# A change to a kernel

A Trainium2 kernel in raw Bass. Each change is traced through the code before it is run; then its result is given, and at the end why.

## The inputs

From the reference program:

~~~python
D_MODEL = 1024
BATCH = 1
SEQ = 256
DEPTH = 1
D_MIX = D_MODEL
ATTN_WIDTH = D_MIX // 2
CONV_WIDTH = D_MIX - ATTN_WIDTH
N_HEADS = 8
HEAD_DIM = ATTN_WIDTH // N_HEADS
CONV_KERNEL = 31
MOBA_BLOCK = 256
MOBA_TOPK = 3
Q_CHUNK = 64
ROPE_THETA = 10000.0
D_FF = -(-8 * D_MODEL // (3 * 256)) * 256
EPS = 1e-6
D_IN = 3 * ATTN_WIDTH + 2 * CONV_WIDTH
DEPTH_2 = 2
CHUNK = 64
Q_BLOCK = 128
N_MIXERS = 2
N_HEADS_2 = 16
HEAD_DIM_2 = 64
D_ATT = N_HEADS_2 * HEAD_DIM_2
SSM_GROUP = 16
D_SSM = D_MODEL
N_GROUPS = D_SSM // SSM_GROUP
STATE = 64
_FF_RAW = -(-8 * D_MODEL // 3)
D_FF_2 = -(-_FF_RAW // 256) * 256
N_FOX = (DEPTH_2 + 1) // 2
N_S5 = DEPTH_2 // 2
DT_MIN = 1e-3
DT_MAX = 1e-1
_drawn_inputs = setup_inputs
def setup_inputs(seed=0):
    out = dict(first_inputs(seed))
    for name, value in second_inputs(seed + 1).items():
        if name != "x":
            out[name + "_2"] = value
    return out
def setup_inputs(seed=0):
    import zlib
    import numpy as np
    out = dict(_drawn_inputs(seed))
    spreads = {}
    factors = {'norm1_g': 3.243,
     'glu_b': 3.31,
     'q_norm_g': 8.0,
     'k_norm_g': 8.0,
     'conv_ln_g': 3.288,
     'conv_ln_b': 3.356,
     'norm2_g': 2.704,
     'fox_q_gain_2': 4.9,
     'fox_k_gain_2': 4.862,
     's5_lam_re_2': 200.0,
     'mix_post_gain_2': 12.055,
     'ffn_pre_gain_2': 7.476,
     'ffn_post_gain_2': 42.208,
     's5_log_dt_2': 54.784,
     's5_lam_im_2': 50.032,
     's5_b_re_2': 64.0,
     's5_b_im_2': 64.0,
     's5_c_re_2': 64.0,
     's5_c_im_2': 64.0}
    for name, (base, spread) in spreads.items():
        noise = np.random.default_rng([zlib.crc32(name.encode()), seed]).standard_normal(out[name].shape)
        drawn = base * np.exp(spread * noise) if base else spread * noise
        out[name] = jnp.asarray(drawn.astype(out[name].dtype))
    for name, factor in factors.items():
        out[name] = (out[name] * factor).astype(out[name].dtype)
    return out
~~~

## The kernel

This version passes the check below. Parts that the changes do not touch are left out, as marked.

~~~python
import math
from contextlib import ExitStack
import numpy as np
import concourse.bass as bass
from concourse import mybir
F32 = mybir.dt.float32
F32R = mybir.dt.float32r
BF16 = mybir.dt.bfloat16
ACT = mybir.ActivationFunctionType
ALU = mybir.AluOpType
AX = mybir.AxisListType
P = 128
TOK = 256
RT = TOK // P
D = 1024
KT = D // P
DFF = 2816
FT = DFF // P
FP = FT // 2
# ... lines 20 to 30 left out
ROWS_LOW, ROWS_HIGH = (0, 1, 2, 3), (4, 5, 6, 7)
# ... lines 32 to 36 left out
T = 8
# ... lines 38 to 40 left out
UNIT = 2048
# ... lines 42 to 46 left out
class Program:
    def __init__(self, nc, ctx, io):
        self.nc, self.ctx, self.io = nc, ctx, io
        self.sems = {}
        self.plan_units()
# ... lines 52 to 58 stand in the diff
        "squares": (("n1", "f1", "fp", "pm0", "f2", "pf0", "s", "pm1", "f3", "pf1"),
                    {"n1": 2, "f1": 2, "fp": 2, "pm0": 4, "f2": 2, "pf0": 4, "s": 2, "pm1": 4, "f3": 2, "pf1": 4}),
        "scale": (("pf0", "pf1"), 1), "first_var": (("pm0", "pf0", "pm1", "pf1"), RT), "second": (("o1", "f1", "o2", "f2", "o3", "f3"), 1),
        "head_sums": (("q", "k", "ln", "blk0", "blk1", "blk2", "blk3"), 1),
# ... lines 63 to 74 left out
    def resolve(self, name):
        stage, _, kind = name.partition("_")
        stages, count = self.KINDS.get(kind, ((), 0))
        if stage not in stages:
            return name, 0
# ... lines 80 to 86 stand in the diff
        shared, _ = self.resolve(name)
        if shared not in self.sems:
            self.sems[shared] = self.ctx.enter_context(self.nc.semaphore(shared))
        return self.sems[shared]
    def past(self, name, value):
        return self.sem(name), self.resolve(name)[1] + value
# ... lines 93 to 96 left out
    def plan_units(self):
        io = self.io
        self.units = []
        self.first = {}
# ... lines 101 to 112 left out
        def k_pairs(name, w, n):
            self.first[name] = len(self.units)
            for i in range(n):
                v = w[i * 256:(i + 1) * 256, :].rearrange("(k p) c -> p k c", p=P)
                parts = 2 if name[2:] == ".down" and i < 2 else 1
                cols = [slice(1024 // parts * j, 1024 // parts * (j + 1)) for j in range(parts)]
# ... lines 119 to 143 left out
        for n, parts in enumerate(self.units):
            self.landed_at.append(16 * len(parts) + (self.landed_at[n - RAW] if n >= RAW else 0))
    def place(self):
        nc, ctx = self.nc, self.ctx
        end = nc.sbuf_usable_end
# ... lines 149 to 157 left out
        self.where = {}
        self.x = fixed("x_res", [P, RT, D], F32)
        self.nat = fixed("nat", [P, RT, D], F32)
        self.actH = fixed("actH", [P, KT, TOK], F32R)
        self.actL = fixed("actL", [P, KT, TOK], F32R)
# ... lines 163 to 165 left out
        self.gb = [fixed(f"postgain{i}", [P, D], F32) for i in range(2)]
        self.ident = fixed("ident", [P, P], F32)
# ... lines 168 to 170 left out
        self.identb = fixed("identb", [P, P], BF16)
# ... lines 172 to 176 left out
        self.halfpi = fixed("halfpi", [P, 1], F32)
# ... lines 178 to 187 left out
        self.nmax, self.rsum, self.rinv = (fixed(n, [P, RT, H2], F32) for n in ("nmax", "rsum", "rinv"))
        R0 = cur
# ... lines 190 to 230 left out
        self.qt, self.kt1 = pen("qt1", [HD, H1, TOK]), pen("kt1", [HD, H1, TOK])
# ... lines 232 to 238 left out
        self.diag = at("diag", [P, 2 * P], F32, self.where["p1"])
# ... lines 240 to 244 left out
        self.sg = pen("sg", [P, 2 * TOK])
# ... lines 246 to 262 left out
        self.Uall = pen("Uall", [P, 16, 4, NCH])
# ... lines 264 to 267 left out
        self.uT = self.nat[:].rearrange("p h (t j c) -> p h t j c", t=T, j=4)
        self.sgT, self.yoT = (at(n, [P, KT, TOK], F32, R0 + 8192 * i) for i, n in enumerate(("sgT", "yoT")))
        self.yoH, self.yoL = (at(n, [P, KT, TOK], F32R, R0 + 8192 * i) for i, n in ((2, "yoH"), (3, "yoL")))
        self.ygT = at("ygT", [P, KT, TOK], F32, self.where["ST"])
# ... lines 272 to 274 left out
        self.Vc = at("Vc", [P, 16, P], F32, self.where["actH"])
        self.Vs = at("Vs", [P, 16, P], F32, self.where["actL"])
# ... lines 277 to 280 left out
        self.ps = ctx.enter_context(nc.psum_tensor("ps", [P, 8, 512], F32))
        dr = lambda n, s: nc.dram_tensor(n, s, F32, kind="Internal").ap()
        self.Rd, self.Od = dr("R_dram", [P, NG, P]), dr("O_dram", [P, NG, P])
        self.Kd = dr("K_dram", [P, NBLK, 2 * P])
        self.Td = dr("T_dram", [P, NG, P])
        self.wrawlow = at("wrawlow", [P, RAW, UNIT], F32R, self.where["wraw"])
        early = {n: at(f"early_{n}", [P, UNIT], F32R, o) for n, o in (
            ("gain", self.where["postgain0"]), ("nat", self.where["nat"]), ("c", R0 + 36864), ("a", R0 + 49152),
            ("b", R0 + 57344), ("d", self.where["Uall"]), ("qt", self.where["qt1"]),
            ("act", self.where["actL"]))}
        self.junk1 = at("junk1", [P, D], F32, self.where["qn"])
        self.junkp = at("junkp", [P, D], F32, self.where["sg"])
        f = self.first
        self.early = {}
        for name, i, buf in (("f1.up", 0, "gain"), ("f1.up", 1, "nat"), ("fox", 0, "gain"), ("fox", 1, "nat"),
                             ("o2", 2, "c"), ("o2", 3, "d"), ("f2.up", 0, "a"), ("f2.up", 1, "b"),
                             ("f2.down", FT // 2 - 1, "d"), ("s", 0, "a"), ("o1", 2, "qt"),
                             ("o3", 2, "c"), ("o3", 3, "d"), ("f3.up", 0, "a"), ("f3.up", 1, "b"),
                             ("f3.down", FT // 2 - 1, "d")):
            self.early[f[name] + i] = early[buf]
        self.early_low = {f["s"]: early["b"], f["f2.down"] + FT // 2 - 1: early["act"]}
        self.free_at, last = [], {}
        for n in range(len(self.units)):
            place = n % RING if n not in self.early else None
            self.free_at.append(last.get(place, 0) if place is not None else 0)
            if place is not None:
# ... lines 307 to 309 left out
        self.hi_done, self.lo_done, self.used = s("hi_done"), s("lo_done"), s("unit_used")
    def high_of(self, n):
        return self.early[n][:] if n in self.early else self.whi[:, n % RING, :]
    def low_of(self, n):
        if n in self.early_low:
            return self.early_low[n][:]
        return self.wrawlow[:, n % RAW, :] if n in self.early else self.wlo[:, n % RING, :]
# ... lines 317 to 319 left out
    def load_unit(self, sp, n0, parts, it=0):
# ... lines 321 to 325 left out
        for cols, view in parts:
            sp.dma_start(dst[:, :, cols], view).then_inc(self.landed[n0 % RAW], 16)
    def load_table_half(self, sp, h):
        slots = self.wraw[:, 2 - 2 * h:4 - 2 * h, :].rearrange("p s (j w) -> p (s j) w", j=2)
        half = self.Td.rearrange("p (j h q) c -> h p j (q c)", j=4, h=2)[h]
# ... lines 331 to 334 left out
    def split_high(self, act, n0, it=0):
        act.wait_ge(self.landed[n0 % RAW], self.landed_at[n0] + 32 * it)
        if self.free_at[n0]:
            act.wait_ge(self.used, self.free_at[n0] + 4 * it)
        act.activation(self.high_of(n0), self.wraw[:, n0 % RAW, :], ACT.Copy).then_inc(self.hi_done, 1)
    def split_low(self, dve, n0, it=0):
        n = n0 + 4 * it
        dve.wait_ge(self.hi_done, n + 1)
        dve.tensor_tensor(self.low_of(n0), self.wraw[:, n0 % RAW, :],
                          self.high_of(n0).bitcast(F32), ALU.subtract).then_inc(self.lo_done, 1)
# ... lines 345 to 348 left out
    def high_piece(self, act, n, i, count, ready, value):
        cols = slice(i * UNIT // count, (i + 1) * UNIT // count)
        done = self.hi_done if i == count - 1 else self.sem(f"unit{n}_high")
        act.wait_ge(ready, value)
        act.activation(self.whi[:, n, cols], self.wraw[:, n, cols], ACT.Copy).then_inc(done, 1)
    def low_piece(self, dve, n, i, count):
        cols = slice(i * UNIT // count, (i + 1) * UNIT // count)
        done = self.lo_done if i == count - 1 else self.sem(f"unit{n}_low")
        if i == count - 1:
            dve.wait_ge(self.hi_done, n + 1)
        else:
# ... lines 360 to 375 stand in the diff
                pe.matmul(out, wh, self.actL[:, k, :], start=False, stop=False)
                last = pe.matmul(out, wl, self.actH[:, k, :], start=False, stop=(i == KT - 1))
# ... lines 378 to 383 stand in the diff
        elif k == 0:
            pe.wait_ge(self.lo_done, n0 + 4 * it + 1)
        ka = 4 * half + k
        if ready is not None:
            pe.wait_ge(*self.past(ready, ka + 1))
        wh, wl = (t[:, k * 512:(k + 1) * 512] for t in (self.high_of(n0), self.low_of(n0)))
        for r in rows:
            out = self.ps[:, banks[r], :]
            xh, xl = self.actH[:, ka, r * P:(r + 1) * P], self.actL[:, ka, r * P:(r + 1) * P]
# ... lines 393 to 395 left out
        if k == 3 and RT - 1 in rows:
            last.then_inc(self.used, 1)
    def mm_first_rows(self, pe, st, n0, banks, order, between):
        for r, h in order:
            pe.wait_ge(self.lo_done, n0 + h + 1)
            for k in range(4):
                if (r, h, k) in between:
                    between[(r, h, k)]()
                pe.wait_ge(*self.past(st + "_act_ready", self.turn_count(st, r, 4 * h + k) + 1))
# ... lines 405 to 412 left out
        for x, w, st, sp_ in ((h, hi, ka == 0, False), (h, lo, False, False), (l, hi, False, ka == kn - 1)):
# ... lines 414 to 416 left out
    def mm_k_pair(self, pe, n0, base, xh, xl, k0, kn, waits=(), step=1, middle=None, late=None, row_one=None):
        pe.wait_ge(self.lo_done, n0 + 1)
        order = [(k, r) for k in range(2) for r in range(RT)] if row_one is None else \
# ... lines 420 to 432 left out
    def mm_last_rows(self, pe, units, base, xh, xl, kn, ready, name, half=None, end=None):
# ... lines 434 to 455 left out
    def tp_spot(self, kt, banks):
        b, h = banks[kt % len(banks)], kt // len(banks)
        return self.ps[:, b, h * TOK:(h + 1) * TOK]
    def keep_warm(self, pe, bank, count=WARM):
        for _ in range(count):
            pe.matmul(self.ps[:, bank, :].rearrange("p (a b) -> p a b", a=4), self.identb[:],
                      self.identb[:].unsqueeze(1).to_broadcast([P, 4, P]), start=True, stop=True)
    def pe_turn_scaled(self, pe, st, banks):
        def one(kt, r):
            last = pe.matmul(self.tp_spot(kt, banks)[:, r * P:(r + 1) * P], self.x[:, r, kt * P:(kt + 1) * P],
                             self.rdiag[:, r, :], start=True, stop=True)
            if r == RT - 1:
                last.then_inc(self.sem(st + "_transposed"), 1)
        def late(kt):
            pe.wait_ge(*self.past(st + "_act_ready", kt - len(banks) + 1))
            for r in range(RT):
                one(kt, r)
# ... lines 473 to 477 left out
    def pe_turn(self, pe, st, banks, n=KT):
        for r in range(RT):
            pe.wait_ge(*self.past(st + "_nat_ready", r + 1))
        for kt in range(n):
            if kt >= len(banks):
                pe.wait_ge(*self.past(st + "_act_ready", kt - len(banks) + 1))
# ... lines 484 to 486 left out
            last.then_inc(self.sem(st + "_transposed"), 1)
    def turn_count(self, st, r, kt):
        if st in ("f1", "fp"):
# ... lines 490 to 494 left out
    def pe_row_turn(self, pe, st, ready, banks, r, part):
        pe.wait_ge(*self.past(ready, 2 * r + part + 1))
        if r > 0:
            pe.wait_ge(*self.past(st + "_act_ready", self.turn_count(st, 0, 4 * part + 3) + 1))
        for kt in range(4 * part, 4 * part + 4):
            pe.transpose(self.row_spot(banks, r, kt), self.x[:, r, kt * P:(kt + 1) * P], self.ident[:])\
              .then_inc(self.sem(st + "_transposed"), 1)
    def act_row_turn(self, act, st, banks, r, kts, gain):
        for kt in kts:
            act.wait_ge(*self.past(st + "_transposed", KT * r + kt // 4 * 4 + 4))
            if kt % 4 >= 2:
                act.wait_ge(*self.past(st + "_act_ready", self.turn_count(st, r, kt - 2) + 1))
            act.activation(self.actH[:, kt, r * P:(r + 1) * P], self.row_spot(banks, r, kt), ACT.Copy,
                           scale=self.vec[:, gain + kt:gain + kt + 1]).then_inc(self.sem(st + "_high_ready"), 1)
    def dve_row_turn(self, dve, st, banks, r, kts, gain):
        for kt in kts:
            dve.wait_ge(*self.past(st + "_high_ready", self.turn_count(st, r, kt) + 1))
            dve.scalar_tensor_tensor(self.actL[:, kt, r * P:(r + 1) * P], self.row_spot(banks, r, kt),
# ... lines 513 to 543 stand in the diff
                  start=True, stop=True).then_inc(self.sem(st + "_spread"), 1)
    def act_spread(self, act, st, bank):
        act.wait_ge(*self.past(st + "_spread", 1))
        act.activation(self.rdiag[:].rearrange("p r t -> p (r t)"), self.ps[:, bank, 0:TOK], ACT.Copy)\
           .then_inc(self.sem(st + "_spread_out"), 1)
    def act_turn(self, act, st, banks, n=KT, gain=None, between=None):
        for kt in range(n):
            if between and kt in between:
                between[kt]()
            act.wait_ge(*self.past(st + "_transposed", kt + 1))
            g = 1.0 if gain is None else self.vec[:, gain + kt:gain + kt + 1]
            act.activation(self.actH[:, kt, :], self.tp_spot(kt, banks), ACT.Copy, scale=g)\
               .then_inc(self.sem(st + "_high_ready"), 1)
    def dve_turn(self, dve, st, banks, n=KT, gain=None, between=None):
        for kt in range(n):
            if between and kt in between:
                between[kt]()
            dve.wait_ge(*self.past(st + "_high_ready", kt + 1))
            hi = self.actH[:, kt, :].bitcast(F32)
            if gain is None:
                i = dve.tensor_tensor(self.actL[:, kt, :], self.tp_spot(kt, banks), hi, ALU.subtract)
            else:
                i = dve.scalar_tensor_tensor(self.actL[:, kt, :], self.tp_spot(kt, banks),
                                             self.vec[:, gain + kt:gain + kt + 1], hi, ALU.mult, ALU.subtract)
            i.then_inc(self.sem(st + "_act_ready"), 1)
    def act_squares(self, act, st, src, r, *ready):
        act.wait_ge(*ready)
        act.activation(self.nat[:, r, :], src, ACT.Square, accum_out=self.ss[:, r:r + 1])\
           .then_inc(self.sem(st + "_squares"), 1)
    def act_post_square(self, act, st, base, first, used, i):
        r = i // 2
        if st[:2] == "pf" and i == 0:
            act.wait_ge(*self.past(st + "_scale", 1))
        act.wait_ge(*(self.past(first, 1), self.past(st + "_normed", 1), self.past(first[:2] + "_second", 1),
                      (self.used, used))[i])
        if i > 1:
            act.wait_ge(*self.past(st + "_squares", i - 1))
        act.activation((self.sg, self.prod)[i % 2][:], self.ps[:, base + i, :], ACT.Square,
                       scale=self.rx[:, 8 + r:9 + r] if st[:2] == "pf" else D ** -0.5,
                       accum_out=self.ss[:, i:i + 1]).then_inc(self.sem(st + "_squares"), 1)
    def act_pre_square(self, act, st, ready, r, out=None):
        act.wait_ge(*self.past(ready, 2 * r + 2))
# ... lines 586 to 589 left out
    def pool_rstd(self, pool, st, mean_of, ready, cols=None, out=None):
# ... lines 591 to 620 left out
    def dve_postnorm(self, dve, st, base, gain, gain_ready, gain_value, first, turn=None):
        def norm(i):
            h = slice(512 * (i % 2), 512 * (i % 2) + 512)
            t, acc, g = self.nat[:, i // 2, h], self.ps[:, base + i, :], gain[:, h]
            if st[:2] == "pf":
                j = dve.scalar_tensor_tensor(t, acc, self.rx[:, i // 2:i // 2 + 1], g, ALU.mult, ALU.mult)
            else:
                j = dve.tensor_tensor(t, acc, g, ALU.mult)
            j.then_inc(self.sem(st + "_normed"), 1)
        def add(r, c):
            h = slice(512 * c, 512 * c + 512)
            dve.scalar_tensor_tensor(self.x[:, r, h], self.nat[:, r, h], self.rs[:, r:r + 1], self.x[:, r, h],
                                     ALU.mult, ALU.add).then_inc(self.sem(st + "_x_ready"), 1)
        dve.wait_ge(*self.past(gain_ready, gain_value))
        dve.wait_ge(*self.past(first, 1))
        norm(1)
        dve.wait_ge(*self.past(st + "_squares", 1))
        norm(0)
        dve.wait_ge(*self.past(st + "_normed", 2))
        dve.wait_ge(*self.past(st + "_rstd", 1))
        for c in range(2):
            add(0, c)
        dve.wait_ge(*self.past(st + "_squares", 3))
        norm(2)
        if turn:
            turn(0, range(4))
        dve.wait_ge(*self.past(st + "_squares", 4))
        norm(3)
        if turn:
            turn(0, range(4, KT))
        dve.wait_ge(*self.past(st + "_rstd", 2))
        dve.wait_ge(*self.past(st + "_normed", 4))
        for c in range(2):
            add(1, c)
        if turn:
            turn(1, range(KT))
# ... lines 657 to 662 left out
    def pe_gated_turn(self, pe, st, f0, it=0, f_step=0, at_end=False):
# ... lines 664 to 667 left out
        bank = self.turn_bank(f0, at_end)
# ... lines 669 to 674 left out
    def pe_pair(self, pe, st, n0, f0, it=0, f_step=0):
        f = f0 + f_step * it
        banks = self.pair_banks(f0)
# ... lines 678 to 684 left out
    def act_pair(self, act, st, n0, f0, it=0, f_step=0):
        f = f0 + f_step * it
        banks = self.pair_banks(f0)
# ... lines 688 to 699 left out
    def act_gated_high(self, act, st, f0, it=0, f_step=0, at_end=False):
# ... lines 701 to 705 left out
    def dve_pair(self, dve, st, n0, f0, it=0, f_step=0):
# ... lines 707 to 718 left out
    def dve_gated_low(self, dve, st, f0, it=0, f_step=0, at_end=False):
# ... lines 720 to 725 left out
    def over_pairs(self, eng, one, prep=None, start=0):
# ... lines 727 to 735 left out
    def pe_ffn(self, pe, st, turn, prep=False, last_units=1, half=None, end=None):
        n = self.first[st + ".up"]
        if st == "f1":
            self.mm_first_rows(pe, st, n, self.pair_banks(0), UNIT_BY_UNIT,
                               {(0, 0, 2): lambda: turn(1, 0), (0, 1, 2): lambda: turn(1, 1)})
        else:
            self.mm_first_rows(pe, st, n, self.pair_banks(0), ROW_BY_ROW,
                               {(0, 1, 2): lambda: turn(1, 0), (1, 0, 0): lambda: turn(1, 1)})
        if prep:
            self.pe_prep(pe, 4, 0)
        self.over_pairs(pe, lambda dn, f0, it, fs: self.pe_pair(pe, st, n + dn, f0, it, fs),
                        (lambda b0, it, bs: self.pe_prep(pe, 4, b0, it, bs)) if prep else None, start=1)
        n = self.first[st + ".down"]
        count = FT // 2
        for i in range(count - last_units):
            pe.wait_ge(*self.past(st + "_glow", max(i + 1, FP - 1)))
            self.mm_k_pair(pe, n + i, 0, self.gH, self.gL, 2 * i, FT,
                           middle=(lambda: self.pe_gated_turn(pe, st, FP - 1, at_end=True)) if i == 1 else None)
            if prep and i % 2 == 1:
                self.pe_prep(pe, 4, FP + i // 2)
        self.mm_last_rows(pe, [n + i for i in range(count - last_units, count)], 0, self.gH, self.gL, FT,
                          lambda ka: self.past(st + "_glow", FP), st, half, end)
# ... lines 758 to 761 left out
    def act_ffn(self, act, st, prep=False):
# ... lines 763 to 782 left out
    def pool_prep(self, pool, b0, it=0, step=0, parts=(0, 1)):
        b = b0 + step * it
        half = b0 // 2 + it if step else b0 // 2
# ... lines 786 to 809 left out
    def pe_prep(self, pe, a, b0, it=0, step=0):
# ... lines 811 to 825 left out
    def act_prep(self, act, a, b0, it=0, step=0):
        b = b0 + step * it
        half = b0 // 2 + it if step else b0 // 2
# ... lines 829 to 844 left out
    def pe_attention(self, pe, st, heads, qt, kt, v, p, pt, sb, tb, o_at, between=None, ready=None, tail=None):
# ... lines 846 to 906 left out
    def dve_attention(self, dve, st, heads, pt, nmax, sb, tb, between=None, after_max=None):
# ... lines 908 to 925 left out
    def pe_heads(self, pe, st, src, heads, ready, value, banks, first_fill, between=None):
# ... lines 927 to 947 left out
    def head_copy(self, name, f, bank):
        dst, gain = {"keys": (self.kt2, FOXK), "queries": (self.qt2, FOXQ)}[name]
# ... lines 950 to 952 left out
    def act_head_copy(self, act, name, f, bank):
        ready, out, src, gain = self.head_copy(name, f, bank)
        act.wait_ge(*ready)
        act.activation(out, src, ACT.Copy, scale=gain).then_inc(self.sem(name + "_out_a"), 1)
    def dve_head_copy(self, dve, name, f, bank):
        ready, out, src, gain = self.head_copy(name, f, bank)
# ... lines 959 to 970 left out
        self.eng, self.sem, self.n = eng, sem, 0
# ... lines 972 to 975 left out
    def wait(self, n=None):
# ... lines 977 to 1024 left out
Y_ORDER = (0, 2, 4, 6, 1, 3, 5, 7)
# ... lines 1026 to 1042 left out
    for i, part in enumerate((PI_A, PI_B, PI_C)):
# ... lines 1044 to 1093 left out
def s5_power_tables(m):
    up, dn = slice(0, 64), slice(64, 128)
    rev = slice(T - 1, None, -1)
    parts = []
# ... lines 1098 to 1142 left out
N1, N2, MIXPRE, FFNPRE, GLUB, DWB, LNG, LNB, SKIP, FOXQ, FOXK = 0, 8, 16, 32, 48, 56, 60, 64, 68, 76, 77
# ... lines 1144 to 1148 left out
def build(nc, io, out):
    with ExitStack() as ctx:
        m = Program(nc, ctx, io)
        sem, ps, first = m.sem, m.ps, m.first
        nmax, rsum, rinv = m.nmax, m.rsum, m.rinv
# ... lines 1154 to 1156 left out
        def _(sp):
            for r in range(RT):
                sp.dma_start(m.x[:, r, :], X_IN[r * P:(r + 1) * P, :]).then_inc(sem(f"x_in{r}"), 16)
            def ffn(st, wg, wu):
                n = first[st + ".up"]
                def pair(n0, c, it):
                    for h in range(2):
                        cols = bass.ds(c, 256) if it is not None else slice(c, c + 256)
# ... lines 1165 to 1205 left out
        def _(pool):
# ... lines 1207 to 1275 left out
        def _(pe):
            idn = m.ident
            pe.wait_ge(*m.past("consts", 1))
            m.keep_warm(pe, 7, 8)
            late = m.pe_turn_scaled(pe, "n1", (4, 5, 6, 7, 2, 3))
# ... lines 1281 to 1325 left out
            m.pe_attention(pe, "a1", (0, H1), m.qt, m.kt1, m.vn, m.p1, m.pt1, (4, 5), (6, 7),
                           lambda r, h: ps[:, r, h * HD:(h + 1) * HD], conv)
# ... lines 1328 to 1341 stand in the diff
            n = first["o1"]
            ao = (("ao_act_ready", 1),)
            m.mm_k_pair(pe, n, 4, m.actH, m.actL, 0, KT, ao, late=second_sums)
            m.mm_k_pair(pe, n + 1, 4, m.actH, m.actL, 2, KT, (("ao_act_ready", 3),), middle=spread_norm)
# ... lines 1346 to 1356 left out
            def forget_logits():
                pe.wait_ge(*m.past("wf_split", 1))
                pe.wait_ge(*m.past("fp_act_ready", RT * KT))
# ... lines 1360 to 1467 left out
                    forgetting_turned(1)
            f2_turn = lambda r, part: m.pe_row_turn(pe, "f2", "pm0_x_ready", ROWS_LOW, r, part)
# ... lines 1470 to 1481 stand in the diff
                pe.wait_ge(*m.past(f"ut{h}", 4))
                for t in range(T):
                    i = T * h + t
# ... lines 1485 to 1497 left out
            def inputs_in(b):
                pe.wait_ge(*m.past("u_out_a" if b < 2 else "u_out_d", b % 2 + 1))
                for q in range(4 * b, 4 * b + 4):
                    for j in range(4):
                        last = pe.matmul(ps[32 * j:32 * j + 32, 4 + b, (q % 4) * P:(q % 4 + 1) * P],
# ... lines 1503 to 1514 stand in the diff
            def from_inputs(b):
                pe.wait_ge(*m.past("turned_in", b + 1))
                pe.matmul(ps[:, b, :].rearrange("p (a c) -> p a c", a=4), m.identb[:],
# ... lines 1518 to 1523 left out
            def from_states(b):
                parts = ((m.X1, 2 * b + 1), (m.X2, 2 * b + 2))
                for i, (states, ready) in enumerate(parts):
                    pe.wait_ge(*m.past("states", ready))
# ... lines 1528 to 1533 left out
            def turn_outputs(h):
                pe.wait_ge(*m.past("y_out_a", 2 * h + 2))
                for t in range(T):
                    i = T * h + t
                    last = pe.transpose(ps[:, 4 + i // 4, (i % 4) * P:(i % 4 + 1) * P],
                                        m.Ysb[:, t, 8 * h:8 * h + 8, :].rearrange("p q c -> p (q c)"), idn[:])
                last.then_inc(sem("y_turned"), 1)
# ... lines 1541 to 1554 left out
            from_inputs(2)
            from_states(1)
            from_inputs(3)
# ... lines 1558 to 1577 stand in the diff
                m.mm_k_pair(pe, first["o3"] + i, 4, m.yoH, m.yoL, 2 * i, KT, (("yo_low", i + 1),), step=0)
            f3_turn = lambda r, part: m.pe_row_turn(pe, "f3", "pm1_x_ready", ROWS_LOW, r, part)
            m.mm_last_rows(pe, [first["o3"] + 2, first["o3"] + 3], 4, m.yoH, m.yoL, KT,
# ... lines 1581 to 1584 left out
        def _(act):
# ... lines 1586 to 1605 left out
            def head_squares(st, banks, unit, sq):
                act.wait_ge(m.used, unit)
# ... lines 1608 to 1622 left out
            act.wait_ge(*m.past("n1_transposed", KT))
# ... lines 1624 to 1769 left out
            def forgetting_high(half):
                act.wait_ge(m.used, n + 15 + half)
# ... lines 1772 to 1815 left out
            for i in range(3, 6):
                m.split_high(act, n + i)
# ... lines 1818 to 1838 stand in the diff
                m.split_high(act, n + i)
            for h in range(2):
# ... lines 1841 to 1849 left out
            def inputs_out(b):
                act.wait_ge(*m.past("v_done", b + 1))
                of = ps[:, 4 + b, :].rearrange("p (q s) -> p q s", q=4)
                act.activation(m.Vc[:, 4 * b:4 * b + 4, :], of, ACT.Copy).then_inc(sem("vc_a"), 1)
                if b == 0:
                    for dst, src in ((slice(0, 64), slice(64, 128)), (slice(64, 128), slice(0, 64))):
                        act.activation(m.Vs[:, 0:4, dst], of[:, :, src], ACT.Copy).then_inc(sem("vc_a"), 1)
            def inputs_swapped(b):
                act.wait_ge(*m.past("v_turned", b + 1))
                for dst, src in ((slice(0, 64), slice(64, 128)), (slice(64, 128), slice(0, 64))):
                    act.activation(m.W[dst, b, :], ps[src, b, :], ACT.Copy).then_inc(sem("v_swapped"), 1)
# ... lines 1861 to 1876 left out
            def outputs_out(b):
                act.wait_ge(*m.past("y_done", b + 1))
                act.activation(m.Ysb[:, :, 4 * b:4 * b + 4, :].rearrange("p t q c -> p q t c"),
                               ps[:, b, :].rearrange("p (q t c) -> p q t c", q=4, t=T), ACT.Copy)\
# ... lines 1881 to 1903 stand in the diff
                if i > 0:
                    yo_high(i - 1)
# ... lines 1906 to 1916 left out
        def _(dve):
# ... lines 1918 to 1941 left out
            def conv(count):
                for _ in range(min(count, len(taps_left))):
                    k, j = taps_left.pop(0)
                    w = m.taps[:, 4 * k + j:4 * k + j + 1]
                    src = m.hpad[:, j, k:k + TOK]
# ... lines 1947 to 1963 left out
            def head_norm1(st, banks, t, ki, rows):
# ... lines 1965 to 1967 left out
                for r in rows:
# ... lines 1969 to 1972 left out
                    halves = m.rtmp[:].rearrange("p (h a d) -> p h a d", a=2, d=32)
# ... lines 1974 to 2017 left out
            for r in range(RT):
                dve.tensor_tensor(m.nat[:, r, 0:AW].rearrange("p (h d) -> p h d", d=HD),
                                  ps[:, r, :].rearrange("p (h d) -> p h d", d=HD),
# ... lines 2021 to 2033 stand in the diff
            for r in range(RT):
                dve.tensor_scalar(m.diag[:, r * P:(r + 1) * P], m.ident[:], m.rs[:, r:r + 1], None, ALU.mult)\
# ... lines 2036 to 2047 left out
            def residual(st, base, out, used, r):
                for c in range(2):
                    if r == 0:
                        dve.wait_ge(*m.past(out + "_first", 1))
                    else:
                        dve.wait_ge(*(m.past(out + "_second", 1) if c == 0 else (m.used, used)))
# ... lines 2054 to 2166 left out
            second = False
# ... lines 2168 to 2176 left out
            second = True
# ... lines 2178 to 2192 left out
            m.dve_postnorm(dve, "pm0", 4, m.gb[0], "gain0_in", 16, "o2_first",
                           lambda r, kts: m.dve_row_turn(dve, "f2", ROWS_LOW, r, kts, FFNPRE))
            for i in range(6, 8):
# ... lines 2196 to 2212 stand in the diff
            for h in range(2):
                dve.wait_ge(*m.past("u_chunked", 2 * h + 2))
                dve.tensor_copy(m.Ur[:, 8 * h:8 * h + 8, 4:8, :].rearrange("p q t c -> p t q c"),
# ... lines 2216 to 2252 left out
            def yg_low(i):
                kt = Y_ORDER[i]
                dve.wait_ge(*m.past("yg_high_ready", i + 1))
                dve.tensor_tensor(m.actL[:, kt, :], m.ygT[:, kt, :], m.actH[:, kt, :].bitcast(F32), ALU.subtract)\
                   .then_inc(sem("yg_act_ready"), 1)
            for i, kt in enumerate(Y_ORDER):
                j, h = divmod(kt, 2)
                dve.wait_ge(*m.past("y_turned", h + 1))
                yT = ps[:, 4 + 2 * h:6 + 2 * h, :].rearrange("p b (t j c) -> p (b t) j c", t=4, j=4)
# ... lines 2262 to 2271 stand in the diff
            def yo_low(i):
                dve.wait_ge(*m.past("yo_high", i + 1))
                t = slice(2 * i, 2 * i + 2)
# ... lines 2275 to 2277 left out
            for i in range(4):
                dve.wait_ge(*m.past("glu_sig", i + 1))
                t = slice(2 * i, 2 * i + 2)
                dve.tensor_tensor(m.yoT[:, t, :], m.ygT[:, t, :], m.sgT[:, t, :], ALU.mult).then_inc(sem("gated"), 1)
# ... lines 2282 to 2334 left out
~~~

## The check

Each version is built for the chip and then run in the instruction-level simulator with its race detector on. The run must end, and the outputs must be finite and agree with the reference within bounds. A version can fail by a data race, a semaphore race, a deadlock, NaN or inf, wrong values, a read of memory that it has not written, or a refusal by the build. The simulator fills memory that was never written with NaN and refuses most reads of bytes that still belong to an earlier tile. The race detector takes semaphore waits and drains, with what follows from them, as order. Queue order serves between TensorE's matmuls and transposes, except in the row-tile case below; on another engine it does not order a compute instruction's write after an earlier compute instruction's read, whatever the distance. It also counts as data races, when nothing orders them, two engines on one PSUM bank and 32-partition quadrant, reads included; two matmuls from different row tiles of one tiling mode into one bank and quadrant; and two Pool instructions in which different Q7 cores both read or both write the same 16 partitions, the cores being counted from each operand's start partition. A wait on an engine's compute instruction covers its earlier compute instructions. Most reads of SBUF or PSUM bytes last written under another tensor's name are refused, padding included.

## Change 1, to the kernel above

~~~diff
--- before.py
+++ after.py
@@ -52,7 +52,7 @@
         self.place()
     KINDS = {
         "nat_ready": (("n1", "ao", "fo"), 2),
-        "diag": (("s",), 2), "spread": (("s",), 1), "spread_out": (("s",), 1),
+        "diag": (("ln", "s"), 2), "spread": (("ln", "s"), 1), "total": (("ln",), 2), "spread_out": (("s",), 1),
         "transposed": (("n1", "ao", "f1", "fp", "fo", "f2", "s", "f3"), 8),
         "high_ready": (("n1", "ao", "f1", "fp", "fo", "f2", "s", "yg", "f3"), 8),
         "act_ready": (("n1", "ao", "f1", "fp", "fo", "f2", "s", "yg", "f3"), 8),
@@ -80,7 +80,7 @@
         counts = {s: count[s] if isinstance(count, dict) else count for s in stages}
         if kind in ("transposed", "high_ready", "act_ready"):
             counts["ao"] = counts["fo"] = KT // 2
-            for s in ("f1", "fp", "f2", "f3"):
+            for s in ("f1", "fp", "f2", "s", "f3"):
                 counts[s] = RT * KT
         return "all_" + kind, sum(counts[s] for s in stages[:stages.index(stage)])
     def sem(self, name):
@@ -360,16 +360,15 @@
             dve.wait_ge(self.sem(f"unit{n}_high"), i + 1)
         dve.tensor_tensor(self.wlo[:, n, cols], self.wraw[:, n, cols], self.whi[:, n, cols].bitcast(F32),
                           ALU.subtract).then_inc(done, 1)
-    def mm_features(self, pe, n0, bank, it=0, ready=None, order=range(KT), middle=None, late=None):
-        pe.wait_ge(self.lo_done, n0 + 4 * it + 1)
+    def mm_features(self, pe, n0, bank, order=range(KT), middle=None, second=None):
+        pe.wait_ge(self.lo_done, n0 + 1)
         high, low = self.high_of(n0), self.low_of(n0)
         for f in range(2):
             out = self.ps[:, bank, f * TOK:(f + 1) * TOK]
+            if second is not None and f == 1:
+                last.then_inc(self.sem("features_half"), 1)
+                out = self.ps[:, second, 0:TOK]
             for i, k in enumerate(order):
-                if late and f == 0 and i in late:
-                    late[i]()
-                if ready is not None and f == 0:
-                    pe.wait_ge(*self.past(ready, i + 1))
                 c = k * 256 + f * P
                 wh, wl = high[:, c:c + P], low[:, c:c + P]
                 pe.matmul(out, wh, self.actH[:, k, :], start=(i == 0), stop=False)
@@ -378,6 +377,18 @@
             if f == 0 and middle:
                 middle()
         last.then_inc(self.used, 1)
+    def mm_tokens(self, pe, st, n0, r, bank):
+        pe.wait_ge(self.lo_done, n0 + 1)
+        out = self.ps[:, bank, r * 256:(r + 1) * 256]
+        for k in range(KT):
+            pe.wait_ge(*self.past(st + "_act_ready", KT * r + k + 1))
+            wh, wl = (t[:, k * 256:(k + 1) * 256] for t in (self.high_of(n0), self.low_of(n0)))
+            xh, xl = self.actH[:, k, r * P:(r + 1) * P], self.actL[:, k, r * P:(r + 1) * P]
+            pe.matmul(out, xh, wh, start=(k == 0), stop=False)
+            pe.matmul(out, xh, wl, start=False, stop=False)
+            last = pe.matmul(out, xl, wh, start=False, stop=(k == KT - 1))
+        if r == RT - 1:
+            last.then_inc(self.used, 1)
     def mm_quarter(self, pe, n0, banks, half, k, ready=None, low=None, rows=range(RT), it=0):
         if low is not None:
             pe.wait_ge(*low)
@@ -513,31 +524,6 @@
                                      self.vec[:, gain + kt:gain + kt + 1],
                                      self.actH[:, kt, r * P:(r + 1) * P].bitcast(F32), ALU.mult, ALU.subtract)\
                .then_inc(self.sem(st + "_act_ready"), 1)
-    def pe_turn_plain(self, pe, st, ready, banks, fill_count):
-        spare = self.tp_spot(KT - 1, banks)[:, (RT - 1) * P:RT * P]
-        def one(kt, r):
-            last = pe.transpose(self.tp_spot(kt, banks)[:, r * P:(r + 1) * P],
-                                self.x[:, r, kt * P:(kt + 1) * P], self.ident[:])
-            if r == RT - 1:
-                last.then_inc(self.sem(st + "_transposed"), 1)
-        def late(kt):
-            pe.wait_ge(*self.past(st + "_act_ready", kt - 5))
-            one(kt, 1)
-        def first_row(part):
-            pe.wait_ge(*self.past(ready, part + 1))
-            for kt in ((0, 1, 2, 3), (6, 7))[part]:
-                one(kt, 0)
-        def rest():
-            for _ in range(fill_count):
-                pe.matmul(spare, self.identb[:], self.identb[:], start=True, stop=True)
-            pe.wait_ge(*self.past(ready, 3))
-            for kt in range(4):
-                one(kt, 1)
-            pe.wait_ge(*self.past(ready, 4))
-            for r in range(RT):
-                for kt in (4, 5):
-                    one(kt, r)
-        return first_row, rest, {2: lambda: late(6), 3: lambda: late(7)}
     def pe_spread(self, pe, st, bank):
         pe.wait_ge(*self.past(st + "_diag", RT))
         pe.matmul(self.ps[:, bank, 0:TOK], self.ones[:], self.rdiag[:].rearrange("p r t -> p (r t)"),
@@ -1328,14 +1314,14 @@
             pe.wait_ge(*m.past("conv_done", 1))
             for j in range(4):
                 total = pe.matmul(ps[:, 3, 0:TOK], m.ones[:], m.cacc[:, j, :], start=(j == 0), stop=(j == 3))
-            total.then_inc(sem("ln_sum"), 1)
+            total.then_inc(sem("ln_total"), 1)
             m.pe_turn(pe, "ao", (0, 1, 2), n=4)
             def second_sums():
                 pe.wait_ge(*m.past("ln_sq_sum", 1))
                 for r in range(RT):
                     last = pe.matmul(ps[:, 3, r:r + 1], m.csum[:, r * P:(r + 1) * P], m.ones[:, 0:1],
                                      start=True, stop=True)
-                last.then_inc(sem("ln_second"), 1)
+                last.then_inc(sem("ln_total"), 1)
             def spread_norm():
                 pe.wait_ge(*m.past("ln_diag", 2))
                 pe.matmul(ps[:, 3, 0:TOK], m.ones[:], m.diag[:], start=True, stop=True).then_inc(sem("ln_spread"), 1)
@@ -1470,12 +1456,24 @@
             m.mm_last_rows(pe, [first["o2"] + 2, first["o2"] + 3], 4, m.actH, m.actL, KT,
                            lambda ka: m.past("fo_act_ready", ka // 2 + 1), "o2",
                            lambda: f2_turn(0, 0), lambda: f2_turn(0, 1))
-            s_first, s_rest, late = m.pe_turn_plain(pe, "s", "pf0_x_ready", (4, 5, 6, 7, 2, 3), 40)
-            m.pe_ffn(pe, "f2", f2_turn, last_units=2, half=lambda: s_first(0), end=lambda: s_first(1))
-            s_rest()
-            for i in range(4):
-                m.mm_features(pe, first["s"] + i, i, ready="s_act_ready" if i == 0 else None,
-                              late=late if i == 0 else None)
+            s_turn = lambda r, part: m.pe_row_turn(pe, "s", "pf0_x_ready", ROWS_HIGH, r, part)
+            m.pe_ffn(pe, "f2", f2_turn, last_units=2, half=lambda: s_turn(0, 0), end=lambda: s_turn(0, 1))
+            m.mm_tokens(pe, "s", first["s"], 0, 0)
+            s_turn(1, 0)
+            s_turn(1, 1)
+            m.mm_tokens(pe, "s", first["s"], 1, 0)
+            def tokens_turned():
+                pe.wait_ge(*m.past("s_tokens", 1))
+                for f in range(2):
+                    for r in range(RT):
+                        c = f * TOK + r * P
+                        last = pe.transpose(ps[:, 0, c:c + P], m.sg[:, r * 256 + f * P:r * 256 + (f + 1) * P], idn[:])
+                last.then_inc(sem("s_features"), 1)
+            for i in range(1, 4):
+                if i == 3:
+                    pe.wait_ge(*m.past("ut1", 1))
+                m.mm_features(pe, first["s"] + i, i, middle=tokens_turned if i == 1 else None,
+                              second=0 if i == 3 else None)
                 if i == 1:
                     m.pe_spread(pe, "s", 4)
             for h in range(2):
@@ -1503,12 +1501,11 @@
                                          m.Uall[:, q, j, :], m.RTab[:, 16 * j + q, :], start=True, stop=True)
                 last.then_inc(sem("v_done"), 1)
             def turn_inputs(b):
-                pe.wait_ge(*m.past("vc_a", 3 + b if b > 0 else 3))
-                for q in range(4 * b, 4 * b + 4):
-                    cols = slice((q % 4) * P, (q % 4 + 1) * P)
-                    last = pe.transpose(ps[:, b, cols], m.Vc[:, q, :], idn[:])
-                    if b == 0:
-                        last = pe.transpose(ps[:, 4, cols], m.Vs[:, q, :], idn[:])
+                parts = ((m.Vc, b, 3 + b),) if b > 0 else ((m.Vc, 0, 1), (m.Vs, 4, 3))
+                for src, bank, ready in parts:
+                    pe.wait_ge(*m.past("vc_a", ready))
+                    for q in range(4 * b, 4 * b + 4):
+                        last = pe.transpose(ps[:, bank, (q % 4) * P:(q % 4 + 1) * P], src[:, q, :], idn[:])
                 last.then_inc(sem("v_turned"), 1)
             def region(q, j):
                 return ps[32 * j:32 * j + 32, q // 4, (q % 4) * P:(q % 4 + 1) * P]
@@ -1558,20 +1555,23 @@
             turn_outputs(0)
             from_states(2)
             from_states(3)
-            turn_outputs(1)
             n = first["glu"]
             pe.wait_ge(m.lo_done, n + 1)
             for i, k in enumerate(Y_ORDER):
+                if i == 1:
+                    turn_outputs(1)
                 pe.wait_ge(*m.past("yg_act_ready", i + 1))
+                if i == 0:
+                    pe.wait_ge(*m.past("y_out_a", 3))
                 for f in range(2):
-                    o, c = ps[:, 3 * f, 0:TOK], k * 256 + f * P
+                    o, c = ps[:, 2 * f, 0:TOK], k * 256 + f * P
                     wh, wl = m.high_of(n)[:, c:c + P], m.low_of(n)[:, c:c + P]
                     pe.matmul(o, wh, m.actH[:, k, :], start=(i == 0), stop=False)
                     pe.matmul(o, wh, m.actL[:, k, :], start=False, stop=False)
                     last = pe.matmul(o, wl, m.actH[:, k, :], start=False, stop=(i == KT - 1))
             last.then_inc(m.used, 1)
             for i in range(1, 4):
-                if i == 3:
+                if i == 2:
                     pe.wait_ge(*m.past("glu_sig", 1))
                 m.mm_features(pe, n + i, i, order=Y_ORDER)
             for i in range(2):
@@ -1818,21 +1818,26 @@
             into_ffn("f2", "pm0", n, FFNPRE)
             m.act_ffn(act, "f2")
             n = first["s"]
-            for i in range(4):
+            for i in range(3):
                 m.act_post_square(act, "pf0", 0, "f2_first", n, i)
+            m.act_row_turn(act, "s", ROWS_HIGH, 0, range(4), MIXPRE + 8)
+            m.act_post_square(act, "pf0", 0, "f2_first", n, 3)
+            m.act_row_turn(act, "s", ROWS_HIGH, 0, range(4, KT), MIXPRE + 8)
             act.wait_ge(*m.past("pf0_squares", 2 * RT))
             act.dma_start(m.RTab[:], m.Rd).then_inc(sem("r_in"), 16)
+            m.act_row_turn(act, "s", ROWS_HIGH, 1, range(KT), MIXPRE + 8)
             act.wait_ge(*m.past("pf0_normed", 2 * RT))
             act.dma_start(m.gb[1][:], io["ffn_post_gain_2"][1:2, :].to_broadcast([P, D])).then_inc(sem("gain1_in"), 16)
-            m.act_turn(act, "s", (4, 5, 6, 7, 2, 3), gain=MIXPRE + 8)
             for r in range(RT):
                 m.act_pre_square(act, "s", "pf0_x_ready", r)
+            act.wait_ge(m.used, n + 1)
+            act.activation(m.sg[:], ps[:, 0, :], ACT.Copy).then_inc(sem("s_tokens"), 1)
             def yo_high(i):
                 act.wait_ge(*m.past("gated", i + 1))
                 act.activation(m.yoH[:, 2 * i:2 * i + 2, :], m.yoT[:, 2 * i:2 * i + 2, :], ACT.Copy)\
                    .then_inc(sem("yo_high"), 1)
             m.split_high(act, n + 2)
-            act.wait_ge(m.used, n + 1)
+            act.wait_ge(*m.past("s_features", 1))
             act.dma_start(m.OTab[:], m.Od).then_inc(sem("o_in"), 16)
             m.act_spread(act, "s", 4)
             for i in (3, 4, 5):
@@ -1881,23 +1886,30 @@
                    .then_inc(sem("y_out_a"), 1)
             outputs_out(0)
             outputs_out(1)
+            act.activation(m.nmax[:, 0, 0:1], m.halfpi[:], ACT.Gelu_apprx_tanh)
             states_swapped(3)
-            act.activation(m.nmax[:, 0, 0:1], m.halfpi[:], ACT.Gelu_apprx_tanh)
             outputs_out(2)
-            for i, kt in enumerate(Y_ORDER + (None,)):
-                if i == 2:
-                    outputs_out(3)
-                if kt is not None:
-                    act.wait_ge(*m.past("y_sum", i + 1))
-                    act.activation(m.ygT[:, kt, :], m.ygT[:, kt, :], ACT.Gelu_apprx_tanh).then_inc(sem("gelu"), 1)
-                if i > 0:
-                    act.wait_ge(*m.past("gelu", i))
-                    act.activation(m.actH[:, Y_ORDER[i - 1], :], m.ygT[:, Y_ORDER[i - 1], :], ACT.Copy)\
-                       .then_inc(sem("yg_high_ready"), 1)
+            def yg_gelu(i):
+                yg = m.ygT[:, Y_ORDER[i], :]
+                act.wait_ge(*m.past("y_sum", i + 1))
+                act.activation(yg, yg, ACT.Gelu_apprx_tanh).then_inc(sem("gelu"), 1)
+            def yg_high(i):
+                kt = Y_ORDER[i]
+                act.wait_ge(*m.past("gelu", i + 1))
+                act.activation(m.actH[:, kt, :], m.ygT[:, kt, :], ACT.Copy).then_inc(sem("yg_high_ready"), 1)
+            for i in range(2):
+                yg_gelu(i)
+                yg_high(i)
+            outputs_out(3)
+            for i in range(2, KT):
+                yg_gelu(i)
+                if i > 2:
+                    yg_high(i - 1)
+            yg_high(KT - 1)
             n = first["glu"]
             for i in range(4):
                 act.wait_ge(m.used, n + i + 1)
-                halves = [ps[:, 0, 0:TOK], ps[:, 3, 0:TOK]] if i == 0 else [ps[:, i, :TOK], ps[:, i, TOK:]]
+                halves = [ps[:, 0, 0:TOK], ps[:, 2, 0:TOK]] if i == 0 else [ps[:, i, :TOK], ps[:, i, TOK:]]
                 act.activation(m.sgT[:, 2 * i, :], halves[0], ACT.Sigmoid)
                 act.activation(m.sgT[:, 2 * i + 1, :], halves[1], ACT.Sigmoid)                   .then_inc(sem("glu_sig"), 1)
                 m.split_high(act, n + 2 + i)
@@ -2021,13 +2033,13 @@
                                   rinv[:, r, 0:H1].unsqueeze(2).to_broadcast([P, H1, HD]), ALU.mult)\
                    .then_inc(sem("ao_nat_ready"), 1)
             def centred():
-                dve.wait_ge(*m.past("ln_sum", 1))
+                dve.wait_ge(*m.past("ln_total", 1))
                 dve.scalar_tensor_tensor(m.cacc[:], ps[:, 3:4, 0:TOK].to_broadcast([P, 4, TOK]), -1.0 / AW,
                                          m.cacc[:], ALU.mult, ALU.add).then_inc(sem("ln_centred"), 1)
             m.dve_turn(dve, "ao", (0, 1, 2), n=4, between={1: centred})
             dve.wait_ge(*m.past("ln_sq", 1))
             dve.reduce_sum(m.csum[:], m.csq[:].rearrange("p j t -> p t j"), AX.X).then_inc(sem("ln_sq_sum"), 1)
-            dve.wait_ge(*m.past("ln_second", 1))
+            dve.wait_ge(*m.past("ln_total", 2))
             dve.tensor_copy(m.ss[:, 0:2], ps[:, 3, 0:2]).then_inc(sem("ln_head_sums"), 1)
             m.split_low(dve, 12)
             dve.wait_ge(*m.past("ln_rstd", 1))
@@ -2196,17 +2208,22 @@
                 m.split_low(dve, n + i)
             m.dve_ffn(dve, "f2")
             n = first["s"]
-            m.dve_postnorm(dve, "pf0", 0, m.gb[1], "gain1_in", 16, "f2_first")
-            m.dve_turn(dve, "s", (4, 5, 6, 7, 2, 3), gain=MIXPRE + 8)
+            m.dve_postnorm(dve, "pf0", 0, m.gb[1], "gain1_in", 16, "f2_first",
+                           lambda r, kts: m.dve_row_turn(dve, "s", ROWS_HIGH, r, kts, MIXPRE + 8))
             m.dve_scale(dve, "s")
             m.split_low(dve, n + 2)
             dve.wait_ge(*m.past("s_spread_out", 1))
             by_step = m.rdiag[:].rearrange("p r t -> p (r t)").rearrange("p (c t) -> p t c", t=T)
             for i in range(4):
-                dve.wait_ge(m.used, n + i + 1)
                 for h in range(2):
-                    dve.tensor_tensor(m.uT[:, h, :, i, :],
-                                      ps[:, i, h * TOK:(h + 1) * TOK].rearrange("p (c t) -> p t c", t=T),
+                    if i == 0:
+                        dve.wait_ge(*m.past("s_features", 1))
+                    elif (i, h) == (3, 0):
+                        dve.wait_ge(*m.past("features_half", 1))
+                    else:
+                        dve.wait_ge(m.used, n + i + 1)
+                    src = ps[:, 0, 0:TOK] if (i, h) == (3, 1) else ps[:, i, h * TOK:(h + 1) * TOK]
+                    dve.tensor_tensor(m.uT[:, h, :, i, :], src.rearrange("p (c t) -> p t c", t=T),
                                       by_step, ALU.mult).then_inc(sem(f"ut{h}"), 1)
                 if i in (1, 2):
                     m.split_low(dve, n + 2 + i)
@@ -2262,10 +2279,7 @@
                 dve.scalar_tensor_tensor(m.ygT[:, kt, :].rearrange("p (c t) -> p t c", t=T), m.uT[:, h, :, j, :],
                                          m.vec[:, SKIP + kt:SKIP + kt + 1], yT[:, :, j, :], ALU.mult, ALU.add)\
                    .then_inc(sem("y_sum"), 1)
-                if i == 3:
-                    yg_low(0)
-                    yg_low(1)
-                if i > 3:
+                if i > 1:
                     yg_low(i - 2)
             for i in range(6, 8):
                 yg_low(i)
~~~

### Trace

1. The hunks in order.
 - `KINDS`: `ln` joins "diag" and "spread", and "total" is new.
 - `resolve`: stage `s` counts RT*KT = 16.
 - `mm_features`: loses `ready`/`late`, gains `second` and `features_half`.
 - `mm_tokens`: new, bank 0, token-major.
 - `pe_turn_plain`: removed.
 - PE: `ln_total`; the `s` phase uses `pe_row_turn` on ROWS_HIGH, bank 0 is turned through `m.sg`, and unit 3's second half goes to bank 0.
 - PE `turn_inputs`: Vc starts at `vc_a` 1.
 - PE GLU: banks 0 and 2, `turn_outputs(1)` later.
 - ACT: row turns among the post squares, a copy to `m.sg`, OTab waits on `s_features`, gelu reordered.
 - DVE: `ln_total`, row turns inside `dve_postnorm`, new waits for `uT`, `yg_low` earlier.

2. Shared counts. `ln_diag` has base 0 and `s_diag` base 2; `ln_spread` base 0 and `s_spread` base 1. `ln_total` reaches 1 and then 2, both from PE, and DVE waits on 1 and then 2. `ln` is not listed in "spread_out". Stage `s` now gives 16 each of transposed, high_ready and act_ready: 8 kt for each of 2 rows, one increment each. The bases of yg and f3 move accordingly through `past`. This closes.

3. `mm_tokens`. xh is [128, 128 tokens] and wh [128, 256], so the output is [tokens, 256] in bank 0, columns 256r. The waits are act_ready 1..8 for row 0 and 9..16 for row 1. Row 1's start clears only bits, and row 0's group has ended. `used` rises once, at r = 1. Bank 0's old readers, norm(0) and square 0, precede the first `s_act_ready`. This closes.

4. `m.sg`. ACT waits `used` n+1 and writes all 512 columns; PE waits `s_tokens` and transposes `r*256+f*128` into column `f*256+r*128`. Bank 0 then holds features by tokens. Could the OTab load overwrite `sg`? It waits on `s_features`, which follows the four transposes. ACT reaches that wait after `split_high(n+2)`, while PE needs only unit n+1, already split, so there is no cycle.

5. Unit 3. PE waits `ut1` 1, so DVE has read both halves of bank 0. f = 0 goes to bank 3 and increments `features_half`; f = 1 goes to bank 0. DVE (3,0) reads bank 3 while PE writes bank 0; DVE (3,1) waits `used` n+4. The next PE turns wait on `ut0` 4, and their destination is in left-out lines.

6. `turn_inputs(0)`: Vc needs `vc_a` 1 and Vs needs 3; ACT has finished reading bank 4 by 3. This closes.

7. GLU. At i = 0, PE waits `y_out_a` 3, so bank 2 has been read. ACT runs gelu 0, high 0, gelu 1, high 1, then outputs_out(3). DVE emits y_sum 3 and then yg_low(0), so PE gets yg_act_ready 1, then `turn_outputs(1)` waits `y_out_a` 4 and writes banks 6 and 7. DVE i = 4 waits y_turned 2. No cycle appears. Unit 2 writes bank 2 after `glu_sig` 1, which follows both sigmoids. This closes.

8. The `s` row turn inside `dve_postnorm`. DVE order is now: squares 3, `norm(2)`, `turn(0, range(4))`, then squares 4. Squares 3 is ACT's i = 2, which waits `f2_second`. Square 3 waits `(self.used, used)` with n = first["s"], the end of every f2.down unit. So turn(0, 0..3) comes before any wait for the end of the last f2.down unit.
 Its writes are `self.actL[:, kt, r * P:(r + 1) * P]`, r = 0, elements 256kt to 256kt+127: 0-127, 256-383, 512-639 and 768-895.

9. Does anything else live in `actL` then? `self.early_low = {f["s"]: early["b"], f["f2.down"] + FT // 2 - 1: early["act"]}`, and early "act" sits at `self.where["actL"]`. It is [P, 2048] F32R, 8192 bytes; `actL` is 8·256·4 = 8192 bytes. The low part of the last f2.down unit therefore fills all of `actL`. With `last_units=2`, that unit is one of the two given to `mm_last_rows`.
 The unit is two k rows of 1024 columns. Row 1's second half, bank 3, reads columns 512-1023 of each: elements 512-1023 and 1536-2047. DVE's writes for kt = 2 and 3 (512-639 and 768-895) lie inside.

10. Is there an order that closes this? The row turn waits `s_high_ready`, from ACT, which waits `s_transposed` 4, from PE's `half=lambda: s_turn(0, 0)`. The body of `mm_last_rows` is left out, but `half` and `end` are separate hooks, and ACT waits f2_second for bank 2 and `used` for bank 3 separately. That fits `half` sitting before the last bank's matmuls, with `end` after them. The s_transposed increments at `half` cover only PE's earlier instructions, so the later reads of the low part would have no edge to the DVE writes.
 In the old code `dve_turn` followed all of `dve_postnorm`, hence squares 4 and the full `used` count. That protection is gone for kt 0..3. The second part, kt 4..7, follows squares 4 and closes.

11. Does the o2 use of the same scheme answer the question? There `actH`/`actL` hold the operand itself: row 0 is rewritten while row 1 is read, and those columns are disjoint. In f2 the operand is gH/gL and `actL` holds a weight part, needed by every row. That separation by row does not carry over. ACT's row turn writes `actH`, and the unit's high part is in "d" at Uall, so that side does not overlap.

12. Weighing. PE reads through `early_act` and DVE writes through `actL` meet on the same bytes with no order. The waits allow DVE's writes during PE's last half of matmuls, which the change aims to overlap. Wrong weights, or a refused read under the other name, could also follow on some timings, but the unordered pair is the nearest fault. The remaining doubt is where the unseen `half` call sits. The forecast is a data race on `actL` at the end of the second FFN.

Verdict before the run: it fails with a data race (chance of passing: 12 in 100).

### Result

The version failed with a data race.

~~~text
RaceCondition: Single-core race (core 0)
WRITE(actL_52) without proper synchronization with prior op READ(early_act_189) which is PE instruction #3221, but this WRITE is only synchronized with PE instructions through #3219.
Prior Instruction I-4185 :  PE Matmult out=[dt.float32@ps_set+1536:[[4096, 128], [1, 512]]] in=[dt.float32r@early_act_189_set+512:[[2048, 128], [1, 512]], dt.float32r@gH_142_set+5248:[[5632, 128], [1, 128]]] start_tensor_calc=False stop_tensor_calc=False tile_size=(128, 128) tile_position=(0, 0) 
Current Instruction I-8136 : DVE TensorScalarPtr wait:S[all_high_ready]>=67 out=[dt.float32r@actL_52_set+512:[[2048, 128], [1, 128]]] in=[dt.float32@ps_set+2176:[[4096, 128], [1, 128]], dt.float32@vectors_65_set+26:[[204, 128], [1, 1]], dt.float32@actH_51_set+512:[[2048, 128], [1, 128]]] op0=AluOpType.mult reverse0=False op1=AluOpType.subtract reverse1=False apply_transpose=False is_tensor_scalar_addr=False is_scalar_tensor_tensor=True is_tensor_tensor_scan=False negate_second_output=False  update:S[all_act_ready]++1
~~~

## Trying a fix

Steps 8 to 10 found this. The WRITE at `actL` +512 is kt = 2 of row 0; `all_high_ready` 67 is base 64 plus 3. PE #3221 reads `early_act` +512 into bank 3, while DVE is ordered only through #3219. A repair can order kt = 2 and 3 after that unit; kt = 0 and 1 touch none of those columns.

~~~diff
--- before.py
+++ after.py
@@ -2209,6 +2209,10 @@
             m.dve_ffn(dve, "f2")
             n = first["s"]
-            m.dve_postnorm(dve, "pf0", 0, m.gb[1], "gain1_in", 16, "f2_first",
-                           lambda r, kts: m.dve_row_turn(dve, "s", ROWS_HIGH, r, kts, MIXPRE + 8))
+            def s_row_turn(r, kts):
+                for kt in kts:
+                    if (r, kt) == (0, 2):
+                        dve.wait_ge(m.used, first["s"])
+                    m.dve_row_turn(dve, "s", ROWS_HIGH, r, (kt,), MIXPRE + 8)
+            m.dve_postnorm(dve, "pf0", 0, m.gb[1], "gain1_in", 16, "f2_first", s_row_turn)
             m.dve_scale(dve, "s")
             m.split_low(dve, n + 2)
~~~

The wait for `used` at `first["s"]`, the count ACT's square 3 uses, covers every read of `early_act` before kt = 2 writes `actL`. It cannot close a cycle: the turns of row 0 need only `pf0_x_ready` 1 and 2, which DVE gives before `norm(2)`. No increment moves. What remains is a second fault behind this one, most likely the turns that wait `ut0` 4 while bank 0 still holds unit 3's second half. Chance of passing: 77 in 100.

The patched version passed the check.

The pass confirms that ordering kt = 2 and 3 after `used` at `first["s"]` is enough in the simulator, with kt = 0 and 1 left before the wait; it was not run on a chip. The patch cures the fault: DVE's writes are now ordered after the reads. It gives up the overlap of those two `actL` writes with the last matmuls. The feared second fault at `ut0` 4 did not show. That the count comes after the unit's last matmul was read from ACT's square 3, since the body of `mm_last_rows` is left out.

## Why change 1 failed

Where two tensor names share bytes, a write under one name must be ordered after the earlier reads, under the other name, of the bytes that it overwrites. Here `("act", self.where["actL"])` and `early_low` in `place` make the sharing. Before the change `dve_turn` followed all of `dve_postnorm`, so squares 4, and through it ACT's wait for `used`, came first. A chip could be harmed too: no wait in the printed code orders the pair, and the Trainium skill's architecture overview calls unsynchronised access a real hazard. Whether a chip then reads wrong weights depends on timing and was not run.

The trace in hindsight. The forecast was right, and by the true cause. Steps 8 to 10 decided it, and they hold for kt = 2 and 3. Step 10 speaks of kt 0..3, but step 9's own ranges put only kt = 2 and 3 in the columns that are still to be read, and the patched version passes with kt = 0 and 1 ahead of the wait.

Step 10 inferred from left-out lines of `mm_last_rows` where `half` sits; the reported read, later than the PE instructions that DVE is ordered after, settles it for the race. It does not show whether `half` stands before all of the last bank's matmuls or among them. Step 4's "already split" for unit n+1, step 5's later PE turns and step 11's reading of o2 also rested on unprinted lines; the patched version keeps those changes and passes in the simulator.

To carry over. When a change moves a write earlier past a semaphore wait, list every tensor whose bytes overlap the write, early weight buffers included, and check that the remaining order covers the earlier reads of the bytes that the write touches.
